# A change to a kernel

A Trainium2 kernel in raw Bass for eight cores. Each change is traced through the code before it is run; then its result is given, and at the end why.

## The inputs

From the reference program:

~~~python
D_MODEL = 1024
BATCH = 8
SEQ = 8192
DEPTH = 4
DEC_BATCH = 32
DEC_SEQ = 64
PAST_LEN = 4096
CHUNK = 64
E_CONV = 1024
G_CONV = 8
E_SGU = 1024
G_SGU = 8
SGU_HEAD = E_SGU // G_SGU
SGU_CHUNK = 128
CONV_W = 3
MIX_WIDTH = E_CONV + E_SGU
IN_COLS = 4 * E_CONV + 3 * E_SGU
EPS = 1e-6
kernel_name = "hymba_shortconv_sgu_streaming_step"
def setup_inputs(seed: int = 0) -> dict:
    key = jax.random.key(seed)
    ks = jax.random.split(key, 16)
    f32 = jnp.float32
    nrm = lambda k, shape, s: jax.random.normal(k, shape, f32) * s
    return {
        "x_prompt": nrm(ks[0], (BATCH, SEQ, D_MODEL), 1.0),
        "x_sample": nrm(ks[1], (DEC_BATCH, DEC_SEQ, D_MODEL), 1.0),
        "state_conv": nrm(ks[2], (DEPTH, DEC_BATCH, CONV_W - 1, E_CONV), 1.0),
        "norm_g": 1.0 + nrm(ks[3], (DEPTH, D_MODEL), 0.02),
        "w_in": nrm(ks[4], (DEPTH, D_MODEL, IN_COLS), D_MODEL ** -0.5),
        "conv_w": nrm(ks[5], (DEPTH, CONV_W, E_CONV), CONV_W ** -0.5),
        "sg_ln_g": 1.0 + nrm(ks[6], (DEPTH, E_SGU), 0.02),
        "sg_ln_b": nrm(ks[7], (DEPTH, E_SGU), 0.02),
        "sg_w": nrm(ks[8], (DEPTH, G_SGU, SGU_CHUNK, SGU_CHUNK), 0.5 * SGU_CHUNK ** -0.5),
        "sg_b": 1.0 + nrm(ks[9], (DEPTH, G_SGU, SGU_CHUNK), 0.1),
        "out_g_conv": 1.0 + nrm(ks[10], (DEPTH, E_CONV), 0.02),
        "out_g_sgu": 1.0 + nrm(ks[11], (DEPTH, E_SGU), 0.02),
        "w_out": nrm(ks[12], (DEPTH, MIX_WIDTH, D_MODEL), 0.5 * MIX_WIDTH ** -0.5),
        "final_g": 1.0 + nrm(ks[13], (D_MODEL,), 0.02),
    }
~~~

## The kernel

This version passes the check below. Parts that the changes do not touch are left out, as marked.

~~~python
import numpy as np
from contextlib import ExitStack
import concourse.bass as bass
import concourse.mybir as mybir
from concourse.bass_utils import run_bass_kernel_spmd
F32 = mybir.dt.float32
BF16 = mybir.dt.bfloat16
F16 = mybir.dt.float16
AF = mybir.ActivationFunctionType
ALU = mybir.AluOpType
D = 1024
DEPTH = 4
EPS = 1e-6
N_CORES = 8
# ... lines 15 to 17 left out
HT = 384
T = 2 * HT
NTB = 6
NSLOT = 8
NPAIR = 28
NOUT = 5
NUNIT = NPAIR + NOUT
UW = 3584
C_CW, C_OGA, C_OGB, C_LNG, C_LNB = 0, 96, 128, 160, 192
C_GAIN = 224
C_TOT = 224 + 16 * DEPTH
class Buf:
    def __init__(self, idx, ap, prev):
        self.idx, self.ap, self.prev = idx, ap, prev
        self.last = {}
        self.dmas = []
    def __call__(self, *parts):
        return [(self, p) for p in parts]
    def note(self, eng, i, is_dma):
        if is_dma:
            self.dmas.append(i)
        else:
            self.last[eng] = i
    def users(self):
        got = set(self.last.values()) | set(self.dmas)
        return got if got else set(self.prev)
class Prog:
    ENGS = ("pe", "act", "dve", "pool", "sp")
# ... lines 46 to 52 left out
    def add(self, eng, fn, reads=(), writes=(), dma=None, ndma=1):
        i = len(self.ops)
        deps = set()
        for r in list(reads) + list(writes):
            if isinstance(r, tuple):
                deps |= r[0].prev
                r[0].note(eng, i, dma is not None)
        for r in reads:
            if r in self.lw:
                deps.add(self.lw[r])
        for w in writes:
            if w in self.lw:
                deps.add(self.lw[w])
            deps.update(self.rd.get(w, ()))
        deps.discard(i)
        for r in reads:
            self.rd.setdefault(r, []).append(i)
        for w in writes:
            self.lw[w] = i
            self.rd[w] = []
        op = dict(id=i, eng=eng, fn=fn, deps=deps, dma=dma, sig=None, need=False,
                  pos=len(self.eng_ops[eng]))
        if dma is not None:
            dma = dma + ("@sw" if eng == "pool" else "@hw")
            op["dma"] = dma
            self.dma_cnt[dma] = self.dma_cnt.get(dma, 0) + ndma
            op["sig"] = (dma, 16 * self.dma_cnt[dma])
        self.ops.append(op)
        self.eng_ops[eng].append(op)
        return i
    def finalize(self):
        for op in self.ops:
            waits = []
            for d in sorted(op["deps"]):
# ... lines 87 to 90 left out
                waits.append(d)
# ... lines 92 to 102 left out
    def emit(self, nc, sems):
        def run(e):
            def body(eng):
                waited = {}
                for op in self.eng_ops[e]:
# ... lines 108 to 114 left out
                    if op["dma"] is not None:
                        for ins in r:
                            ins.then_inc(sems[op["dma"]], 16)
                    elif op["need"]:
                        r.then_inc(sems[("eng", e)], 1)
# ... lines 120 to 129 left out
def build_nc(NT=64, DEPTH=DEPTH):
    nc = bass.Bass("TRN2", target_bir_lowering=False)
    def din(name, shape):
        return nc.dram_tensor(name, list(shape), F32, kind="ExternalInput").ap()
    def dout(name, shape):
        return nc.dram_tensor(name, list(shape), F32, kind="ExternalOutput").ap()
    TS = NSEQ_S * LS
    NBLK = NT + TS // 128
    NTI = NBLK // NTB
# ... lines 139 to 142 left out
    wd = din("wu", [DEPTH, NPAIR, 128, 2048])
    wod = din("wo", [DEPTH, 128, 32 * 512])
    cstd = din("cst", [128, C_TOT])
    gnd = din("gn", [2, D])
    sgwd = din("sg_w", [DEPTH, 128, 8, 128])
    sgbd = din("sg_b", [DEPTH, 1024])
    lngd = din("sg_ln_g", [DEPTH, D])
    lnbd = din("sg_ln_b", [DEPTH, D])
    yp = dout("yp", [NT * 128, D])
    ys = dout("ys", [TS, D])
    ncp = dout("ncp", [128, DEPTH * 8 * 2])
    ncs = dout("ncs", [128, DEPTH * 8 * 8])
    nvo = dout("nv", [DEPTH, TS, D])
    wsc = nc.dram_tensor("wsc", [DEPTH, NPAIR, 128, UW], F16, kind="Internal").ap()
    wos = nc.dram_tensor("wos", [DEPTH, 128, 32 * 512], BF16, kind="Internal").ap()
    xsc = nc.dram_tensor("xsc", [NBLK * 128, D], F32, kind="Internal").ap()
    xnsc = nc.dram_tensor("xnsc", [NBLK * 128, D], F16, kind="Internal").ap()
    cur = [(nc.sbuf_base + 63) // 64 * 64]
    def sb(name, shape, dtype, at=None):
        nbytes = int(np.prod(shape[1:])) * (4 if dtype == F32 else 2)
        off = cur[0] if at is None else at
        if at is None:
            cur[0] += (nbytes + 63) // 64 * 64
        return nc.alloc_sbuf_tensor_at(name, list(shape), dtype, offset=off)[:]
# ... lines 167 to 180 stand in the diff
    sq_at = cur[0]
    SQ = sb("sq", [128, NSQ, 2, T], BF16)
    SQH = sb("sqh", [128, NSQ, 2 * T], F16, at=sq_at)
# ... lines 184 to 190 stand in the diff
    GN = sb("gnb", [128, 1024], F32)
    BNST = sb("bnst", [128, NTB, 2, 6], F32)
    MV = sb("mv", [128, NTB, 4], F32)
    RS = sb("rs", [128, 2, 8], F32)
    MH = sb("mh", [128, 8], F32)
    SS = sb("ss", [128, 8], F32)
    FT = sb("ft", [128, NF, 2 * FW], F32)
    assert cur[0] <= nc.sbuf_top, (cur[0], nc.sbuf_top)
    nc.alloc_sbuf_tensor("arena", [128, (cur[0] - nc.sbuf_base + 3) // 4], F32)
    PS = nc.alloc_psum_tensor("bank", [128, 8, 512], F32)[:]
    P = Prog()
    f_free = [(i, frozenset()) for i in range(NF)]
    def falloc():
        i, prev = f_free.pop(0)
        return Buf(i, FT[:, i, :], prev)
    def ffree(b):
        f_free.append((b.idx, frozenset(b.users())))
# ... lines 208 to 214 left out
    def cc(col):
        return CST[:, col:col + 1]
    steps = [(l, t) for l in range(DEPTH) for t in range(NTI)]
    NS = len(steps)
# ... lines 219 to 221 left out
    def out_chunks(u):
        c0 = (u - NPAIR) * 7
# ... lines 224 to 231 left out
    def emit_wload(n):
# ... lines 233 to 242 left out
        c0, nch = out_chunks(u)
# ... lines 244 to 249 left out
    def first_unit(n):
        u, sl = n, n % NSLOT
        if u < NPAIR:
            combos(WR[:, sl, :], wres(sl))
            P.add("sp", lambda eng: [eng.dma_start(out=wsc[0, u], in_=WR[:, sl, :])], reads=wres(sl),
                  writes=[f"wsc0_{u}"], dma=f"wst{sl}")
        else:
            c0, nch = out_chunks(u)
            P.add("sp", lambda eng: [eng.dma_start(out=wos[0, :, c0 * 512:(c0 + nch) * 512], in_=WRB[:, sl, 0:nch * 512])],
                  reads=wres(sl), writes=[f"wos0_{u}"], dma=f"wst{sl}")
    def raw_upto(n):
        while raw_next[0] < min(n, NUNIT):
# ... lines 262 to 266 left out
    prep = dict(layer=None, todo=[], pend=[], n=0)
    def prep_begin(l):
        prep.update(layer=l, todo=list(range(NPAIR)), pend=[])
    def prep_gain():
        l = prep["layer"]
        if l is None or not prep["pend"] or prep["pend"][0][2]:
            return
# ... lines 274 to 287 stand in the diff
        if l is None:
            return
        if prep["pend"]:
            u, k, _ = prep["pend"].pop(0)
            res = [f"st{k}_{p}" for p in range(7)]
            combos(ST[:, k, :], res)
            P.add("sp", lambda eng, u=u, k=k: [eng.dma_start(out=wsc[l, u], in_=ST[:, k, :])], reads=res,
                  writes=[f"wsc{l}_{u}"], dma=f"stst{k}")
    def prep_fetch():
        l = prep["layer"]
        if l is not None and prep["todo"] and len(prep["pend"]) < NST:
            u = prep["todo"].pop(0)
            k = prep["n"] % NST
            prep["n"] += 1
# ... lines 302 to 310 stand in the diff
        c0, nch = out_chunks(u)
        P.add("pool", lambda eng: [eng.dma_start(out=wos[l, :, c0 * 512:(c0 + nch) * 512], in_=wod[l, :, c0 * 512:(c0 + nch) * 512])],
              writes=[f"wos{l}_{u}"], dma=f"wo{u}")
    def layer_loads(l):
        par = l % 2
        P.add("pool", lambda eng: [eng.dma_start(out=WMT[:, par, :, :], in_=sgwd[l])], writes=[f"wmt{par}"], dma=f"wmtl{par}")
    def bias_load(l):
        P.add("pool", lambda eng: [eng.dma_start(out=GBP, in_=sgbd[l:l + 1, :].broadcast_to([128, 1024]))],
              writes=["gbp"], dma="gbpl")
    def layer_prep(l):
        par = l % 2
        P.add("dve", lambda eng: eng.memset(WMT[64:128, par, :, 0:64], 0.0), reads=[f"wmt{par}"], writes=[f"wmt{par}"])
        for h in range(2):
            b = 6 + h
            P.add("pe", lambda eng, b=b, h=h: eng.matmul(
                PS[:, b, :], ONE1, WMT[:, par, h * 4:(h + 1) * 4, :], start=True, stop=True),
                reads=[f"wmt{par}", "one"], writes=[f"ps{b}"])
            for gi in range(4):
                g = h * 4 + gi
                P.add("dve", lambda eng, b=b, g=g, gi=gi: eng.scalar_tensor_tensor(
                    out=GBP[:, g * 128:(g + 1) * 128], in0=PS[:, b, gi * 128:(gi + 1) * 128],
                    scalar=cc(C_LNB + l * 8 + g), in1=GBP[:, g * 128:(g + 1) * 128], op0=ALU.mult, op1=ALU.add),
                    reads=[f"ps{b}", "cst", "gbp"], writes=[f"gbp"])
    def sample_loads(l):
        P.add("pool", lambda eng: [
            eng.dma_start(out=WMS[0:64, :, 0:64], in_=sgwd[l, 0:64, :, 0:64]),
            eng.dma_start(out=WMS[64:128, :, 64:128], in_=sgwd[l, 0:64, :, 0:64])],
            writes=["wms"], dma="wmsl", ndma=2)
    def gain_load(l, eng="pool"):
        P.add(eng, lambda eng: [eng.dma_start(out=GN, in_=gnd[l:l + 1, :].broadcast_to([128, 1024]))],
              writes=["gn"], dma="gnl")
    def src_rows(gb):
        return xp[gb * 128:(gb + 1) * 128, :] if gb < NT else xs[(gb - NT) * 128:(gb - NT + 1) * 128, :]
    def dst_rows(gb):
        return yp[gb * 128:(gb + 1) * 128, :] if gb < NT else ys[(gb - NT) * 128:(gb - NT + 1) * 128, :]
    def x_load(l, gb, eng="sp"):
        b = falloc()
        src = src_rows(gb) if l == 0 else xsc[gb * 128:(gb + 1) * 128, :]
        P.add(eng, lambda eng: [eng.dma_start(out=b.ap[:, 0:1024], in_=src)], reads=[f"xd{gb}"] if l else [],
              writes=b(0), dma=f"fl{b.idx}{eng}")
# ... lines 351 to 359 stand in the diff
        xap = b.ap[:, 0:1024]
        tap, tres = xt(k)
        P.add("act", lambda eng: eng.activation(out=tap, in_=xap, func=AF.Square, scale=1.0 / 32.0,
                                                accum_out=SS[:, si:si + 1]),
              reads=b(0), writes=tres + [f"ss{si}"])
        rsqrt(SS[:, si:si + 1], 1, f"ss{si}")
        return si
    def rms_gain(b, k, si, last=False):
        xap = b.ap[:, 0:1024]
        tap, tres = xt(k)
        out = xap if last else tap
# ... lines 371 to 385 stand in the diff
            P.add("sp", lambda eng, hf=hf: [eng.dma_start_transpose(
                out=XN[:, 2 * hf:2 * hf + 2, :, :].rearrange("p a k t -> p (a k) t"),
                in_=xnsc[r0 + hf * HT:r0 + (hf + 1) * HT, :])],
                reads=[f"xnd{t * NTB + hf * 3 + i}" for i in range(3)], writes=[f"xn{2 * hf}", f"xn{2 * hf + 1}"], dma=f"xnl{hf}")
    def xn_combos():
        for o, a, b, op in ((4, 2, 3, ALU.add), (2, 0, 2, ALU.subtract), (5, 4, 0, ALU.subtract), (6, 1, 5, ALU.subtract)):
            P.add("dve", lambda eng, o=o, a=a, b=b, op=op: eng.tensor_tensor(
                out=XN[:, o, :, :], in0=XN[:, a, :, :], in1=XN[:, b, :, :], op=op),
                reads=[f"xn{a}", f"xn{b}"], writes=[f"xn{o}"])
# ... lines 395 to 398 left out
    def product(it, p, bank, start):
        xo, wp = OPERAND[p]
        if it.kind == "v":
            i, sls = it.i, it.slots
            def mm(eng):
                ins = None
                for k in range(4):
                    ins = eng.matmul(PS[:, bank, :], XN[:, xo, k, i * 128:(i + 1) * 128], WR[:, sls[k], wp * 512:(wp + 1) * 512],
# ... lines 407 to 409 left out
        else:
            sl = it.slot
            def mm(eng):
                ins = None
                for k in range(4):
                    ins = eng.matmul(PS[:, bank, 0:HT], WR[:, sl, wp * 512 + k * 128:wp * 512 + (k + 1) * 128], XN[:, xo, k, :],
# ... lines 416 to 427 left out
        it.x, it.y, it.z = 3 * k, 3 * k + 1, 3 * k + 2
        it.n = 512 if it.kind == "v" else HT
        it.s = falloc()
# ... lines 431 to 454 left out
    def rest(it):
# ... lines 456 to 459 left out
        if it.kind == "v":
            it.d1, it.d2 = falloc(), falloc()
            out1 = it.d1.ap[:, 0:1024].rearrange("p (c t) -> p c t", c=2)
            it.out2, res1, it.res2 = it.d2.ap[:, 512:1024], it.d1(0), it.d2(1)
        else:
            it.d = falloc()
# ... lines 466 to 468 left out
        yz, y = PS[:, it.y:it.y + 2, 0:n], it.y
        s12 = it.s.ap[:, 0:2 * n].rearrange("p (c t) -> p c t", c=2)
        P.add("dve", lambda eng: eng.tensor_tensor(out=out1, in0=yz, in1=s12, op=ALU.add),
              reads=[f"ps{y}", f"ps{y + 1}"] + it.s(0, 1), writes=res1)
    carry = []
    def do_step(s):
        l, t = steps[s]
        par = l % 2
        ubase = s * NUNIT
        last_layer = l == DEPTH - 1
        mixed = t == NTI - 1
        gb0 = t * NTB
        pre = l == 0 and t + 1 < NTI
        def slot(u):
            return (ubase + u) % NSLOT
        def need(u):
            if s == 0:
                raw_upto(u)
        items = []
        for i in range(3):
            it = Item()
            it.kind, it.i, it.slots = "v", i, [slot(k) for k in range(4)]
            it.release = [ubase + k for k in range(4)] if i == 2 else []
            it.need = 4
            items.append(it)
        for m in range(4):
            for q in range(4):
# ... lines 496 to 499 left out
                items.append(it)
# ... lines 501 to 507 left out
        def ln(it, which):
            b = it.d1 if which == 0 else it.d2
            tb = it.i + 3 * which
            gb = gb0 + tb
            rr = b(0) if which == 0 else b(0, 1)
            mvr = f"mv{tb}"
            for half in range(2):
                P.add("dve", lambda eng, half=half: eng.bn_stats(BNST[:, tb, half, :], b.ap[:, half * 512:(half + 1) * 512]),
                      reads=rr, writes=[f"bnst{tb}_{half}"])
            P.add("dve", lambda eng: eng.bn_aggr(MV[:, tb, 0:2], BNST[:, tb, :, :]),
                  reads=[f"bnst{tb}_0", f"bnst{tb}_1"], writes=[mvr])
            rsqrt(MV[:, tb, 1:2], 1, mvr)
            P.add("pool", lambda eng: eng.tensor_scalar(
                out=MV[:, tb, 2:3], in0=MV[:, tb, 0:1], scalar1=MV[:, tb, 1:2], scalar2=-1.0, op0=ALU.mult, op1=ALU.mult),
                reads=[mvr], writes=[mvr])
        def ln_apply(it, which):
            b = it.d1 if which == 0 else it.d2
            tb = it.i + 3 * which
            gb = gb0 + tb
            rr = b(0) if which == 0 else b(0, 1)
            mvr = f"mv{tb}"
            P.add("act", lambda eng: eng.activation(
                out=VN[:, tb, :], in_=b.ap[:, 0:1024], func=AF.Identity, scale=MV[:, tb, 1:2], bias=MV[:, tb, 2:3]),
                reads=rr + [mvr], writes=[f"vn{tb}"])
            if gb >= NT:
                P.add("act", lambda eng: eng.activation(
                    out=b.ap[:, 0:1024], in_=b.ap[:, 0:1024], func=AF.Identity, scale=MV[:, tb, 1:2], bias=MV[:, tb, 2:3]),
# ... lines 535 to 542 stand in the diff
        A = {}
        def a_gate_in(m):
            h, c = A[m]["h"], A[m]["c"]
            if mixed:
                ch = falloc()
                hv = pv(h)
                cv = pv(c)
                o = pv(ch, 0, FW)
                P.add("dve", lambda eng: eng.tensor_tensor(out=o[:, :, 2:514], in0=cv[:, :, 0:512], in1=hv[:, :, 0:512], op=ALU.mult),
                      reads=h(0, 1, 2, 3) + c(0, 1, 2, 3), writes=ch(0))
                for i in range(2):
                    P.add("dve", lambda eng, i=i: eng.tensor_tensor(
                        out=o[:, i, 514:778].rearrange("p (s c) -> p s c", s=NSEQ_S)[:, :, 2:66],
                        in0=cv[:, i, 512:768].rearrange("p (s c) -> p s c", s=NSEQ_S),
                        in1=hv[:, i, 512:768].rearrange("p (s c) -> p s c", s=NSEQ_S), op=ALU.mult),
                        reads=h(0, 1, 2, 3) + c(0, 1, 2, 3), writes=ch(1 + i))
                P.add("pool", lambda eng: eng.tensor_copy(o[:, :, 0:2], PST[:, l, 2 * m:2 * m + 2, :]), reads=[f"pst{l}_{m}"], writes=ch(3))
                for i in range(2):
                    c0 = (l * 8 + 2 * m + i) * 8
# ... lines 562 to 587 left out
        def a_tap(m, i):
            if i == 0:
                A[m]["acc"] = falloc()
            acc, ch = A[m]["acc"], A[m]["ch"]
# ... lines 592 to 597 left out
        def a_conv(m, i):
            acc, ch = A[m]["acc"], A[m]["ch"]
# ... lines 600 to 616 left out
        def square(y, k, i):
            P.add("act", lambda eng: eng.activation(out=SQ[:, k, i, :], in_=pv(y)[:, i, :], func=AF.Square),
                  reads=y(2 * i, 2 * i + 1), writes=[f"sq{k}_{i}"])
        def ycat(y, z, j, col):
            for i in (1, 0):
                P.add("dve", lambda eng, i=i: eng.scalar_tensor_tensor(
                    out=YC[:, j + i, :], in0=pv(y)[:, i, :], scalar=cc(col + i), in1=pv(z)[:, i, :], op0=ALU.mult, op1=ALU.mult),
                    reads=y(0, 1, 2, 3) + z(0, 1, 2, 3) + ["cst"], writes=[f"yc{j + i}"])
            ffree(y)
            ffree(z)
        def sq_add(m, base):
            k = [(base + i) % 4 for i in range(4)]
            for a, b in {1: ((0, 1),), 3: ((2, 3), (0, 2))}.get(m, ()):
                a, b = k[a], k[b]
                P.add("dve", lambda eng, a=a, b=b: eng.tensor_tensor(out=SQ[:, a, :, :], in0=SQ[:, a, :, :], in1=SQ[:, b, :, :], op=ALU.add),
                      reads=[f"sq{x}_{i}" for x in (a, b) for i in range(2)], writes=[f"sq{a}_0", f"sq{a}_1"])
            if m == 3:
# ... lines 634 to 648 stand in the diff
        def mix_mm(g):
            for hf, tbs in ((0, (0, 1, 2, 3)), (1, (4, 5))):
                def mm(eng, hf=hf, tbs=tbs):
                    ins = None
                    for tb in tbs:
                        wm = WMS[:, g, :] if gb0 + tb >= NT else WMT[:, par, g, :]
                        ins = eng.matmul(PS[:, 6 + hf, (tb % 4) * 128:(tb % 4 + 1) * 128], VN[:, tb, g * 128:(g + 1) * 128], wm,
                                         start=True, stop=True)
                    return ins
                P.add("pe", mm, reads=[f"vn{tb}" for tb in tbs] + [f"wmt{par}"] + (["wms"] if mixed else []),
                      writes=[f"ps{6 + hf}"])
        def mix_out(m, i):
            g = 2 * m + i
            if i == 0:
                B[m]["m"] = falloc()
# ... lines 664 to 666 left out
            def stt(out, in0, in1, rb):
                P.add("dve", lambda eng: eng.scalar_tensor_tensor(
                    out=out, in0=in0, scalar=cc(C_LNG + l * 8 + g), in1=in1, op0=ALU.mult, op1=ALU.add),
                    reads=rb + ["gbp", "cst"], writes=mb(2 * i, 2 * i + 1))
            bank = PS[:, 6:8, :].rearrange("p a c -> p (a c)")
            if not mixed:
                stt(o.rearrange("p (b t) -> p b t", b=6), bank[:, 0:768].rearrange("p (b t) -> p b t", b=6),
                    gp.unsqueeze(1).broadcast_to([128, 6, 128]), ["ps6", "ps7"])
            else:
                stt(o[:, 0:512].rearrange("p (b t) -> p b t", b=4), bank[:, 0:512].rearrange("p (b t) -> p b t", b=4),
                    gp.unsqueeze(1).broadcast_to([128, 4, 128]), ["ps6"])
                stt(o[:, 512:768].rearrange("p (b t) -> p b t", b=4), bank[:, 512:768].rearrange("p (b t) -> p b t", b=4),
# ... lines 679 to 720 stand in the diff
                if it.i == 2:
                    apply_next(0)
                elif it.i == 1 and carry:
                    carry.pop(0)()
            elif it.kind == "a":
                if m == 0 and it.q < 2:
                    apply_next(2 + 2 * it.q)
                elif it.q == 0:
                    silu(A[m - 1]["z"], 1)
                elif it.q == 1:
                    square(A[m - 1]["acc"], m - 1, 0)
                elif it.q == 3:
                    a_tap(m, 0)
            elif it.q == 0:
                silu(A[3]["z"] if m == 0 else B[m - 1]["z"], 1)
            elif m == 0:
# ... lines 737 to 739 left out
        def act_second(it):
            m = it.m
            if it.kind == "v":
                if it.i == 2:
                    apply_next(1)
                elif it.i == 0 and carry:
                    carry.pop(0)()
            elif it.kind == "a":
                if m == 0 and it.q < 2:
                    apply_next(3 + 2 * it.q)
                elif it.q == 0:
                    silu(A[m - 1]["z"], 0)
# ... lines 752 to 758 stand in the diff
                silu(A[3]["z"] if m == 0 else B[m - 1]["z"], 0)
            elif m == 0:
                square(A[3]["acc"], 3, 1)
            else:
                square(B[m - 1]["m"], m, 1)
        def vec_early(it):
# ... lines 765 to 767 left out
            elif it.kind == "a" and it.q == 0:
# ... lines 769 to 773 left out
            elif it.kind == "b" and it.q == 0:
# ... lines 775 to 778 left out
                else:
                    B[m] = {}
                    gate(B[m - 1]["u"], B[m - 1]["m"])
        def vec(it):
            m = it.m
# ... lines 784 to 825 stand in the diff
                    ycat(B[m - 1]["m"], B[m - 1]["z"], 8 + 2 * (m - 1), C_OGB + l * 8 + 2 * (m - 1))
        for it in items:
            if it.kind == "v":
                it.m = None
        prev = None
        for it in items:
            need(min(it.need + 2, NPAIR))
# ... lines 833 to 835 left out
            if prev is not None:
                last_sum(prev)
            vec_early(it)
            act_first(it)
            if prev is not None:
                last_product(prev)
            if it.kind == "a" and it.m == 0 and it.q == 0 and t == 0:
# ... lines 843 to 850 stand in the diff
            act_second(it)
            if it.kind == "a":
                A.setdefault(it.m, {})
            vec(it)
            rest(it)
            if it.kind == "a":
                A[it.m]["hcbz"[it.q]] = it.d
            elif it.kind == "b":
# ... lines 859 to 861 left out
        if t == 0 and l + 1 < DEPTH:
            prep_begin(l + 1)
        X = {}
        obank = [6, 7] + [3 - prev.x + i for i in range(3)] + [prev.x + i for i in range(3)]
        on = [0]
        blocks = [(h, 3 * g + i) for g in range(2) for h in range(2) for i in range(3)]
        obk = {}
        def o_mm(i, part):
            h, tb = blocks[i]
            bank = obank[on[0] % 8]
            on[0] += 1
            obk[(i, part)] = bank
            cs = [h * 16 + part * 8 + kk for kk in range(8)]
            def mm(eng):
                ins = None
                for kk, c in enumerate(cs):
                    sl = slot(NPAIR + c // 7)
                    ins = eng.matmul(PS[:, bank, :], YC[:, part * 8 + kk, tb * 128:(tb + 1) * 128],
                                     WRB[:, sl, (c % 7) * 512:(c % 7 + 1) * 512], start=(kk == 0), stop=(kk == 7))
                return ins
            P.add("pe", mm, reads=[f"yc{part * 8 + kk}" for kk in range(8)] +
                  sorted({f"w{slot(NPAIR + c // 7)}_{c % 7}" for c in cs}), writes=[f"ps{bank}"])
        def evac(i, part):
            h, tb = blocks[i]
            bank = obk[(i, part)]
            b = X[tb]
            xh = b.ap[:, h * 512:(h + 1) * 512]
            P.add("dve", lambda eng: eng.scalar_tensor_tensor(
                out=xh, in0=PS[:, bank, :], scalar=RS[:, part, tb:tb + 1], in1=xh, op0=ALU.mult, op1=ALU.add),
                reads=[f"ps{bank}", f"rs{part}"] + b(0), writes=b(0))
# ... lines 892 to 923 stand in the diff
            jobs.append((i, 1))
            if i + LEAD < 12:
                jobs.append((i + LEAD, 0))
        last_use = {}
        for jn, (i, part) in enumerate(jobs):
            for kk in range(8):
                last_use[NPAIR + (blocks[i][0] * 16 + part * 8 + kk) // 7] = jn
        for tb in range(4):
            X[tb] = x_load(l, gb0 + tb)
        for jn, (i, part) in enumerate(jobs):
            o_mm(i, part)
            for u in range(NPAIR, NUNIT):
                if last_use[u] == jn:
                    release_unit(ubase + u)
            if jn == 0:
# ... lines 939 to 945 left out
                    square(B[3]["m"], 0, k)
                ycat(B[3]["m"], B[3]["z"], 14, C_OGB + l * 8 + 6)
                sq_add(2, 1)
                sq_add(3, 1)
                for tb in range(4, NTB):
# ... lines 951 to 978 stand in the diff
            while carry:
                carry.pop(0)()
        if l + 1 < DEPTH:
            if t < NOUT:
                per = 1 if NTI >= NOUT else NOUT
                for u in range(t * per, min(NOUT, (t + 1) * per)):
                    cast_out(l + 1, NPAIR + u)
            if t == NTI - 2:
                layer_loads(l + 1)
            if mixed:
                assert not prep["todo"] and not prep["pend"]
# ... lines 990 to 993 left out
    def pre_out(tb):
        b, k, si = xb[tb]
        rms_gain(b, k, si)
        xn_store(k, tb)
        ffree(b)
    P.add("pool", lambda eng: eng.memset(ONES, 1.0 / 1024.0), writes=["ones"])
    P.add("pool", lambda eng: eng.memset(MH, -0.5), writes=["mh"])
    P.add("pool", lambda eng: eng.memset(ONE1, 1.0), writes=["one"])
    xb = [x_load(0, tb) for tb in range(2)]
    gain_load(0, "sp")
    xb += [x_load(0, tb) for tb in range(2, NTB + 2)]
# ... lines 1005 to 1019 stand in the diff
    bias_load(0)
    P.add("sp", lambda eng: [eng.dma_start(out=SST, in_=scd)], writes=["sst"], dma="scl")
    xn_combos()
    for s in range(NS):
        do_step(s)
    P.add("sp", lambda eng: [eng.dma_start(out=ncp, in_=PST.rearrange("p l j r -> p (l j r)"))],
          reads=[f"pst{l}_{m}" for l in range(DEPTH) for m in range(4)], dma="ncpst")
    P.add("sp", lambda eng: [eng.dma_start(out=ncs, in_=SNEW.rearrange("p l j r -> p (l j r)"))],
          reads=[f"snew{l}_{m}_{i}" for l in range(DEPTH) for m in range(4) for i in range(2)], dma="ncsst")
    P.finalize()
    with ExitStack() as es:
        sems = {}
        for i, s in enumerate(P.sem_names()):
# ... lines 1033 to 1040 left out
def make_in_maps(inputs, NT=64, n_cores=N_CORES):
    g = {k: np.asarray(v, dtype=np.float32) for k, v in inputs.items()}
    win, wout = g["w_in"], g["w_out"]
    depth = win.shape[0]
    wu = np.empty((depth, NPAIR, 128, 4, 512), np.float32)
    wk = win.reshape(depth, 2, 4, 128, 7168)
    QUART = ((0, 0), (1, 0), (1, 1), (0, 1))
    for k in range(4):
        for p, (kh, ch) in enumerate(QUART):
            wu[:, k, :, p, :] = wk[:, kh, k, :, 5120 + ch * 512:5632 + ch * 512]
    def pair(u, c0):
        for p, (kh, ch) in enumerate(QUART):
            blk = wk[:, kh, :, :, c0 + ch * 128:c0 + (ch + 1) * 128]
            wu[:, u, :, p, :] = blk.transpose(0, 2, 1, 3).reshape(depth, 128, 512)
    for m in range(4):
        for q, o in enumerate((0, 2048, 1024, 3072)):
            pair(4 + 4 * m + q, o + m * 256)
        for q, o in enumerate((4096, 6144)):
            pair(20 + 2 * m + q, o + m * 256)
    wo = wout.reshape(depth, 16, 128, 2, 512).transpose(0, 2, 3, 1, 4).reshape(depth, 128, 32 * 512)
    def chan(a):
        return a.reshape(-1, 128).T
    cst = np.concatenate([chan(g[k]) for k in ("conv_w", "out_g_conv", "out_g_sgu", "sg_ln_g", "sg_ln_b")], axis=1)
    gain = g["norm_g"].reshape(depth, 2, 4, 128)
    gain = np.stack([gain[:, kh] for kh, ch in QUART], axis=1).transpose(3, 0, 1, 2).reshape(128, depth * 16)
    cst = np.ascontiguousarray(np.concatenate([cst, gain], axis=1))
    shared = dict(wu=np.ascontiguousarray(wu.reshape(depth, NPAIR, 128, 2048)), wo=np.ascontiguousarray(wo), cst=cst,
                  gn=np.stack([g["norm_g"][0], g["final_g"]]),
                  sg_w=np.ascontiguousarray(g["sg_w"].transpose(0, 3, 1, 2)),
                  sg_b=np.ascontiguousarray(g["sg_b"].reshape(depth, 1024)),
                  sg_ln_g=np.ascontiguousarray(g["sg_ln_g"]), sg_ln_b=np.ascontiguousarray(g["sg_ln_b"]))
    maps = []
    for c in range(n_cores):
        m = dict(shared)
        m["xp"] = np.ascontiguousarray(g["x_prompt"][c, :NT * 128])
        m["xs"] = np.ascontiguousarray(g["x_sample"][NSEQ_S * c:NSEQ_S * (c + 1)].reshape(NSEQ_S * LS, D))
        sc = g["state_conv"][:, NSEQ_S * c:NSEQ_S * (c + 1)].reshape(depth, NSEQ_S, 2, 8, 128)
        m["sc"] = np.ascontiguousarray(sc.transpose(4, 0, 3, 1, 2).reshape(128, depth * 64))
        maps.append(m)
    return maps
def unpack(r, depth=DEPTH):
    yp = r["yp"]
    ys = r["ys"].reshape(NSEQ_S, LS, D)
    ncp = r["ncp"].reshape(128, depth, 8, 2).transpose(1, 3, 2, 0).reshape(depth, 2, D)
    ncs = r["ncs"].reshape(128, depth, 8, NSEQ_S, 2).transpose(1, 3, 4, 2, 0).reshape(depth, NSEQ_S, 2, D)
    nv = r["nv"].reshape(depth, NSEQ_S, LS, D)
    return yp, ys, ncp, ncs, nv
def kernel(x_prompt, x_sample, state_conv, norm_g, w_in, conv_w, sg_ln_g, sg_ln_b,
# ... lines 1089 to 1094 left out
    res = run_bass_kernel_spmd(nc, in_maps, core_ids=list(range(N_CORES)))
# ... lines 1096 to 1109 left out
~~~

## The check

Each version is built for the chip and then run in the instruction-level simulator with its race detector on. The run must end, and the outputs must be finite and agree with the reference within bounds. A version can fail by a data race, a semaphore race, a deadlock, NaN or inf, wrong values, a read of memory that it has not written, or a refusal by the build. The simulator fills memory that was never written with NaN and refuses most reads of bytes that still belong to an earlier tile.

## Change 1, to the kernel above

~~~diff
--- before.py
+++ after.py
@@ -167,14 +167,14 @@
     NF = 8
     FW = 784
     NSQ = 4
-    NST = 1
+    NST = 2
     ONES = sb("ones", [128, 8], BF16)
     ONE1 = sb("one", [128, 128], BF16)
     CST = sb("cst", [128, C_TOT], F32)
     PST = sb("pst", [128, DEPTH, 8, 2], F32)
     SST = sb("sst", [128, DEPTH * 8 * 8], F32)
     SNEW = sb("snew", [128, DEPTH, 8, 8], F32)
-    XT = sb("xtok", [128, 2, 1024], F16)
+    XT = sb("xtok", [128, 1024], F16)
     XN = sb("xn", [128, 7, 4, HT], F16)
     VN = sb("vn", [128, NTB, 1024], BF16)
     YC = sb("ycat", [128, 16, T], BF16)
@@ -184,7 +184,9 @@
     wr_at = cur[0]
     WR = sb("wring", [128, NSLOT, UW], F16)
     WRB = sb("wringb", [128, NSLOT, UW], BF16, at=wr_at)
+    st_at = cur[0]
     ST = sb("stage", [128, NST, UW], F16)
+    LNR = sb("lnrow", [128, NST, UW // 2], F32, at=st_at)
     WMT = sb("wmt", [128, 2, 8, 128], BF16)
     WMS = sb("wms", [128, 8, 128], BF16)
     GBP = sb("gbp", [128, 1024], F32)
@@ -274,14 +276,16 @@
         u, k, _ = prep["pend"][0]
         prep["pend"][0] = (u, k, True)
         c0 = C_GAIN + 16 * l
-        if u < 4:
-            io = ST[:, k, 0:2048].rearrange("p (a c) -> p a c", a=4)
-            gv = CST[:, c0:c0 + 16].rearrange("p (a k) -> p a k", a=4)[:, :, u:u + 1].broadcast_to([128, 4, 512])
-        else:
-            io = ST[:, k, 0:2048].rearrange("p (a c) -> p a c", a=16)
-            gv = CST[:, c0:c0 + 16].unsqueeze(2).broadcast_to([128, 16, 128])
-        res = [f"st{k}_{p}" for p in range(4)]
-        P.add("pool", lambda eng: eng.tensor_tensor(out=io, in0=io, in1=gv, op=ALU.mult), reads=res + ["cst"], writes=res)
+        for kh, (p0, p1) in enumerate(((0, 3), (1, 2))):
+            quad = ST[:, k, 0:2048].rearrange("p (a c) -> p a c", a=4)[:, p0:p1 + 1:p1 - p0, :]
+            for kk in range(4):
+                if u < 4 and kk != u:
+                    continue
+                io = quad if u < 4 else quad[:, :, kk * 128:(kk + 1) * 128]
+                col = c0 + p0 * 4 + kk
+                res = [f"st{k}_{p0}", f"st{k}_{p1}"]
+                P.add("act", lambda eng, io=io, col=col: eng.activation(out=io, in_=io, func=AF.Copy, scale=cc(col)),
+                      reads=res + ["cst"], writes=res)
     def prep_tick():
         prep_gain()
         l = prep["layer"]
@@ -302,9 +306,8 @@
             P.add("pool", lambda eng, u=u, k=k: [eng.dma_start(out=ST[:, k, 0:2048], in_=wd[l, u])],
                   writes=[f"st{k}_{p}" for p in range(7)], dma=f"stl{k}")
             prep["pend"].append((u, k, False))
-    def ticks():
-        prep_tick()
-        for _ in range(-(-(NPAIR + 1) // (3 * (NTI - 1))) - 1):
+    def prep_flush():
+        while prep["layer"] is not None and (prep["todo"] or prep["pend"]):
             prep_fetch()
             prep_tick()
     def cast_out(l, u):
@@ -351,9 +354,9 @@
         return b
     ss_n = [0]
     def xt(k):
-        if k < 2:
-            return XT[:, k, :], [f"xt{k}"]
-        return SQH[:, k - 2, 0:1024], [f"sq{k - 2}_0", f"sq{k - 2}_1"]
+        if k < 0:
+            return XT, ["xt"]
+        return SQH[:, k, 0:1024], [f"sq{k}_0", f"sq{k}_1"]
     def rms_sum(b, k):
         si = ss_n[0] % 8
         ss_n[0] += 1
@@ -371,15 +374,19 @@
         P.add("dve", lambda eng: eng.scalar_tensor_tensor(out=out, in0=xap, scalar=SS[:, si:si + 1], in1=GN,
                                                           op0=ALU.mult, op1=ALU.mult),
               reads=b(0) + [f"ss{si}", "gn"], writes=b(0) if last else tres)
-    def rms_scale(b, k, si):
+    def rms_scale(b, k, si, eng):
         xap = b.ap[:, 0:1024]
         tap, tres = xt(k)
-        P.add("pool", lambda eng: eng.tensor_scalar(out=tap, in0=xap, scalar1=SS[:, si:si + 1], scalar2=None, op0=ALU.mult),
-              reads=b(0) + [f"ss{si}"], writes=tres)
+        if eng == "act":
+            P.add("act", lambda eng: eng.activation(out=tap, in_=xap, func=AF.Copy, scale=SS[:, si:si + 1]),
+                  reads=b(0) + [f"ss{si}"], writes=tres)
+        else:
+            P.add("dve", lambda eng: eng.tensor_scalar(out=tap, in0=xap, scalar1=SS[:, si:si + 1], scalar2=None, op0=ALU.mult),
+                  reads=b(0) + [f"ss{si}"], writes=tres)
     def xn_store(k, gb):
         tap, tres = xt(k)
         P.add("sp", lambda eng: [eng.dma_start(out=xnsc[gb * 128:(gb + 1) * 128, :], in_=tap)],
-              reads=tres, writes=[f"xnd{gb}"], dma=f"xnst{k}")
+              reads=tres, writes=[f"xnd{gb}"], dma=f"xnst{k + 1}")
     def xn_load(t):
         r0 = t * T
         for hf in range(2):
@@ -535,8 +542,8 @@
                     reads=rr + [mvr], writes=rr)
                 for gx, op in ((gbuf[0], ALU.mult), (gbuf[1], ALU.add)):
                     P.add("pool", lambda eng, gx=gx, op=op: eng.tensor_tensor(
-                        out=b.ap[:, 0:1024], in0=b.ap[:, 0:1024], in1=gx.ap[:, 0:1024], op=op),
-                        reads=rr + gx(0), writes=rr)
+                        out=b.ap[:, 0:1024], in0=b.ap[:, 0:1024], in1=gx[0], op=op),
+                        reads=rr + gx[1], writes=rr)
                 P.add("sp", lambda eng: [eng.dma_start(out=nvo[l, (gb - NT) * 128:(gb - NT + 1) * 128, :], in_=b.ap[:, 0:1024])],
                       reads=rr, dma=f"fs{b.idx}")
             ffree(b)
@@ -634,15 +641,16 @@
                 a = k[0]
                 P.add("dve", lambda eng: eng.tensor_tensor(out=SQ[:, a, 0, :], in0=SQ[:, a, 0, :], in1=SQ[:, a, 1, :], op=ALU.add),
                       reads=[f"sq{a}_0", f"sq{a}_1"], writes=[f"sq{a}_0"])
-        def rstd(part, bank, base):
+        def rstd(part, bank, base, col=0):
             def mm(eng):
                 ins = None
                 for tb in range(NTB):
-                    ins = eng.matmul(PS[:, bank, tb:tb + 1], SQ[:, base, 0, tb * 128:(tb + 1) * 128], ONES[:, 0:1],
+                    ins = eng.matmul(PS[:, bank, col + tb:col + tb + 1], SQ[:, base, 0, tb * 128:(tb + 1) * 128], ONES[:, 0:1],
                                      start=True, stop=True)
                 return ins
             P.add("pe", mm, reads=[f"sq{base}_0", "ones"], writes=[f"ps{bank}"])
-            P.add("dve", lambda eng: eng.tensor_copy(RS[:, part, 0:NTB], PS[:, bank, 0:NTB]),
+        def rstd_out(part, bank, col=0):
+            P.add("dve", lambda eng: eng.tensor_copy(RS[:, part, 0:NTB], PS[:, bank, col:col + NTB]),
                   reads=[f"ps{bank}"], writes=[f"rs{part}"])
             rsqrt(RS[:, part, 0:NTB], NTB, f"rs{part}")
         B = {}
@@ -679,42 +687,32 @@
                     gp[:, 0:64].unsqueeze(1).broadcast_to([128, 4, 64]), ["ps7"])
         gbuf = []
         if mixed:
+            prep_flush()
             for src in (lngd, lnbd):
-                b = falloc()
-                P.add("pool", lambda eng, b=b, src=src: [eng.dma_start(out=b.ap[:, 0:1024], in_=src[l:l + 1, :].broadcast_to([128, 1024]))],
-                      writes=b(0), dma=f"fl{b.idx}p")
-                gbuf.append(b)
+                k = len(gbuf)
+                P.add("pool", lambda eng, k=k, src=src: [eng.dma_start(out=LNR[:, k, 0:1024], in_=src[l:l + 1, :].broadcast_to([128, 1024]))],
+                      writes=[f"st{k}_{p}" for p in range(7)], dma=f"stl{k}")
+                gbuf.append((LNR[:, k, 0:1024], [f"st{k}_{p}" for p in range(7)]))
         xpre = {}
+        def pre_at(k):
+            return (gb0 + NTB + k, -1) if k >= 3 else (gb0 + 2 * NTB + k, k + 1)
+        def pre_ok(k):
+            return l == 0 and t + (1 if k >= 3 else 2) < NTI
         def pre_load(k):
-            if pre:
-                xpre[k] = x_load(0, gb0 + NTB + k)
+            if pre_ok(k):
+                xpre[k] = x_load(0, pre_at(k)[0])
         def pre_sum(k):
-            if pre:
-                xpre[k] = (xpre[k], rms_sum(xpre[k], k % 2))
+            if pre_ok(k):
+                xpre[k] = (xpre[k], rms_sum(xpre[k], pre_at(k)[1]))
         def pre_out(k):
-            if pre:
+            if pre_ok(k):
                 b, si = xpre[k]
-                rms_gain(b, k % 2, si)
-                xn_store(k % 2, gb0 + NTB + k)
-                ffree(b)
-        def late_load():
-            if l == 0 and t + 2 < NTI:
-                for k in range(2):
-                    xpre[6 + k] = x_load(0, gb0 + 2 * NTB + k)
-        def late_sum(k):
-            if l == 0 and t + 2 < NTI:
-                xpre[6 + k] = (xpre[6 + k], rms_sum(xpre[6 + k], k))
-        def late_out(k):
-            if l == 0 and t + 2 < NTI:
-                b, si = xpre[6 + k]
-                rms_gain(b, k, si)
-                xn_store(k, gb0 + 2 * NTB + k)
+                gb, xk = pre_at(k)
+                rms_gain(b, xk, si)
+                xn_store(xk, gb)
                 ffree(b)
         def apply_next(n):
             ln_apply(items[n // 2], n % 2)
-            if n == 5:
-                for b in gbuf:
-                    ffree(b)
         def act_first(it):
             m = it.m
             if it.kind == "v":
@@ -752,7 +750,8 @@
                 elif it.q == 1:
                     square(A[m - 1]["acc"], m - 1, 1)
                 elif it.q == 2:
-                    pre_sum(2 + m)
+                    if m > 0:
+                        pre_sum(2 + m)
                 else:
                     a_tap(m, 1)
             elif it.q == 0:
@@ -784,42 +783,42 @@
             if it.kind == "v":
                 if it.i > 0:
                     ln(items[it.i - 1], 1)
-                if it.i == 0:
-                    prep_fetch()
-                elif it.i == 1:
-                    while carry:
+                for _ in range(1 if it.i == 0 else len(carry)):
+                    if carry:
                         carry.pop(0)()
-                else:
-                    prep_gain()
             elif it.kind == "a":
                 if it.q == 0:
                     if m == 0:
                         ln(items[2], 1)
                 elif it.q == 1:
-                    pre_load(2 + m)
                     if m == 0:
-                        ticks()
+                        prep_tick()
                     if m > 0:
                         ycat(A[m - 1]["acc"], A[m - 1]["z"], 2 * (m - 1), C_OGA + l * 8 + 2 * (m - 1))
                 elif it.q == 2:
                     if m > 0:
                         sq_add(m - 1, 0)
                     a_gate_in(m)
+                    if m < 3:
+                        pre_load(3 + m)
                 else:
                     a_conv(m, 0)
-                    pre_out(2 + m)
+                    if m == 0:
+                        prep_fetch()
+                    else:
+                        pre_out(2 + m)
             elif it.q == 0:
                 mix_out(m, 0)
-                if m == 2:
+                if m == 1:
                     prep_fetch()
-                elif m == 3:
-                    prep_gain()
                 if m == 1:
                     sq_add(3, 0)
                 elif m > 1:
                     sq_add(m - 2, 1)
             else:
                 mix_out(m, 1)
+                if m == 1:
+                    rstd_out(0, 7, 256)
                 if m == 0:
                     ycat(A[3]["acc"], A[3]["z"], 6, C_OGA + l * 8 + 6)
                 else:
@@ -843,8 +842,8 @@
                 layer_prep(l)
             if it.kind == "b":
                 mix_mm(2 * it.m + it.q)
-                if it.m == 2 and it.q == 0:
-                    rstd(0, it.y, 0)
+                if it.m == 1 and it.q == 1:
+                    rstd(0, 7, 0, 256)
             sixth(it)
             if prev is not None:
                 last_grab(prev)
@@ -892,32 +891,32 @@
             if part == 0 or h == 0:
                 return
             gb = gb0 + tb
-            k = tb + 2 if tb < 4 else tb - 4
-            def final():
-                si = hold.pop(0)
-                rms_gain(b, k, si, last=True)
-                P.add("sp", lambda eng: [eng.dma_start(out=dst_rows(gb), in_=b.ap[:, 0:1024])], reads=b(0), dma=f"fs{b.idx}")
-                ffree(b)
-            def norm():
+            k = tb % 4
+            si = []
+            def total():
+                si.append(rms_sum(b, k))
+            def scale(eng):
                 if last_layer:
-                    hold.append(rms_sum(b, k))
-                    if later:
-                        later.pop(0)()
-                    later.append(final)
-                    return
-                rms_scale(b, k, rms_sum(b, k))
-                xn_store(k, gb)
+                    rms_gain(b, k, si[0], last=True)
+                    P.add("sp", lambda eng: [eng.dma_start(out=dst_rows(gb), in_=b.ap[:, 0:1024])], reads=b(0), dma=f"fs{b.idx}")
+                else:
+                    rms_scale(b, k, si[0], eng)
+                    xn_store(k, gb)
                 ffree(b)
             if not last_layer:
-                P.add("sp", lambda eng: [eng.dma_start(out=xsc[gb * 128:(gb + 1) * 128, :], in_=b.ap[:, 0:1024])],
-                      reads=b(0), writes=[f"xd{gb}"], dma=f"fs{b.idx}")
+                P.add("act", lambda eng: [eng.dma_start(out=xsc[gb * 128:(gb + 1) * 128, :], in_=b.ap[:, 0:1024])],
+                      reads=b(0), writes=[f"xd{gb}"], dma=f"fa{b.idx}")
             if tb < NTB - 2:
-                norm()
+                total()
+                if later:
+                    later.pop(0)("act")
+                later.append(scale)
             else:
-                carry.append(norm)
-                if last_layer and tb == NTB - 1:
-                    carry.append(lambda: later.pop(0)())
-        hold, later = [], []
+                if later:
+                    later.pop(0)("act")
+                carry.append(total)
+                carry.append(lambda: scale("dve"))
+        later = []
         LEAD = 4
         jobs = [(i, 0) for i in range(LEAD)]
         for i in range(12):
@@ -951,28 +950,37 @@
                     X[tb] = x_load(l, gb0 + tb)
                 if s + 1 < NS:
                     xn_load(steps[s + 1][1])
-                late_load()
+                for k in range(2):
+                    pre_load(k)
             if jn == LEAD - 1:
                 for k in range(LEAD - 1):
                     evac(k, 0)
-                rstd(1, obank[on[0] % 8], 1)
+            elif jn == LEAD:
+                bank = obank[on[0] % 8]
                 on[0] += 1
+                rstd(1, bank, 1)
                 evac(LEAD - 1, 0)
-            elif jn >= LEAD:
+                rstd_out(1, bank)
+            if jn >= LEAD:
                 evac(i, part)
             if part == 1:
-                if i in (1, 9):
-                    ticks()
-                elif i == 4:
+                if i in (0, 3, 8):
+                    prep_gain()
+                if i in (1, 4):
+                    prep_tick()
+                if i in (2, 5):
                     prep_fetch()
-                elif i == 8:
-                    prep_gain()
-                if i in (3, 4):
-                    late_sum(i - 3)
-                if i in (5, 6):
-                    late_out(i - 5)
-                if i == 6 and s + 1 < NS:
-                    xn_combos()
+                if i in (2, 3, 9):
+                    pre_sum({2: 0, 3: 1, 9: 2}[i])
+                if i in (3, 4, 10):
+                    pre_out({3: 0, 4: 1, 10: 2}[i])
+                if i == 5:
+                    pre_load(2)
+                if i == 6:
+                    while later:
+                        later.pop(0)("act")
+                    if s + 1 < NS:
+                        xn_combos()
                 if i == 1 and mixed and l + 1 < DEPTH:
                     bias_load(l + 1)
         if s + 1 == NS:
@@ -1005,15 +1013,17 @@
     P.add("sp", lambda eng: [eng.dma_start(out=CST, in_=cstd)], writes=["cst"], dma="cload")
     for n in range(NSLOT):
         emit_wload(n)
-    for tb in range(NTB + 2):
-        k = (2, 3, 4, 5, 0, 1, 2, 3)[tb]
+    for tb in range(NTB + 3):
+        k = (0, 1, 2, 3, -1, 0, 1, 2, 3)[tb]
         si = rms_sum(xb[tb], k)
         xb[tb] = (xb[tb], k, si)
         if tb > 0:
             pre_out(tb - 1)
+        if tb == 1:
+            xb.append(x_load(0, NTB + 2))
         if tb == NTB:
             xn_load(0)
-    pre_out(NTB + 1)
+    pre_out(NTB + 2)
     P.add("dve", lambda eng: eng.memset(WMS, 0.0), writes=["wms"])
     P.add("dve", lambda eng: eng.memset(PST, 0.0), writes=[f"pst{l}_{m}" for l in range(DEPTH) for m in range(4)])
     layer_loads(0)
~~~

### Trace

1. The hunks, in diff order.
 - Allocation: `NST` goes 1 to 2 and `XT` drops from `[128, 2, 1024]` to `[128, 1024]`. `LNR` (F32) aliases `ST` at `st_at`.
 - `prep_gain` moves from Pool to ACT. `ticks` gives way to `prep_flush`.
 - `xt(k)` now maps k=-1 to `XT` and 0..3 to `SQH`. `rms_scale` runs on ACT or DVE. `xnst{k + 1}` is the new DMA name.
 - `ln_apply` reads `gx[0]` under resources `gx[1]`.
 - `rstd` is split, with part 0 now in bank 7 at column 256.
 - `gbuf` lives in `LNR`. The `pre_*` functions are renumbered.
 - Act and vec placement changes. `norm` becomes `total` and `scale`, and the `xsc` store moves to the ACT queue.
 - The output loop and the preamble are rescheduled.

2. Does `quad` pick the right gain? `p0:p1+1:p1-p0` gives 0:4:3, panels 0 and 3, then 1:3:1, panels 1 and 2. `QUART` gives kh 0, 1, 1, 0, so each pair shares kh. Columns `c0 + p0*4 + kk` are c0+0..3 and c0+4..7. For `u < 4` only kk == u runs, over whole 512-column panels. For u=4 the four kk slices have 128 columns each. The operands are fp16 SBUF with a [128,1] fp32 scale, and ACTIVATE accepts a pointer scale. The values match the old product.

3. Can two stages collide? `prep["n"] % NST` alternates 0, 1 and `len(pend) < 2` bounds the fetches. A third fetch writes `st0_*`, whose store was already listed as a reader. `prep_flush` alternates fetch and tick until both lists are empty, so it ends at build time. The assert `not prep["todo"] and not prep["pend"]` then holds in the mixed step. In the last layer the lists are already empty. That closes.

4. Who writes `LNR` before Pool reads it? The DMA writes `LNR[:, k, 0:1024]` for k=0, 1 and claims `st{k}_0..6`. Row pitch is 1792 × 4 = 7168 bytes, the same as an `ST` row of 3584 × 2, so slot k covers the same bytes. `ln_apply` reads those names. The next fetch comes after `prep_begin`, and writes the same names. The order is kept.

5. Are all xn rows stored? The preamble covers blocks 0..8, with the ninth load added at tb=1 after `pre_out(0)` freed a buffer (eight loads had filled NF=8). Step 0 handles k=3..5 as blocks 9..11, and k=0..2 as blocks 12..14. At t=9 k=3..5 gives blocks 63..65 and k=0..2 is disabled. NBLK=66, so the last row is reached once.

6. Does the FT pool run dry? At jn=0 six X buffers and two prefetches make eight, as `late_load` did before. By i=5 prefetches 0 and 1 are out and X0, X1 are freed through `later`, so `pre_load(2)` finds room. In the A phase at q=3, m=1, the live set is about two prefetches, ch, the b product, the sums and acc, roughly six. The exact frees in the item helpers are left out, but no growth to eight shows, and `gbuf` no longer takes two.

7. Carry order: tb 4 appends total, scale and tb 5 the same. The next step pops total4 in `act_second` of i=0, scale4 in `vec`, total5 in `act_first` of i=1, scale5 in `vec`. `si` is filled before each use. At i=4, 5 and 6 `later` drains tb 0, 1, 2; tb 3 drains at i=10. It is consistent.

8. Bank 7: `mix_mm(3)` writes columns 0..255 there, and `rstd(0, 7, 0, 256)` writes 256..261. `mix_out` reads `bank[:, 0:768]`, bank 7 columns 0..255. The readers are DVE under `ps7`, and the PE write precedes both in the dependency list. `sq_add(3, 0)` at m=1, q=0 precedes the sum. Each matmul is a lone start=True group, so cleared bits hurt nothing. For part 1, `rstd_out` comes before the first `evac(0, 1)`.

9. The `xsc` store on ACT uses `fa{b.idx}`; `b.note` records it, and reuse of the buffer waits on its users. `x_load` reads `xd{gb}`, so DRAM order is by semaphore too.

10. Space. `NST` adds 7168 and `XT` returns 2048, a growth of 5120 bytes. All allocations are printed, in bytes per partition:
 - XN 21504, VN 12288, YC 24576, SQ 12288: 70656.
 - WR 57344, ST 14336: 142336.
 - WMT 4096, WMS 2048, GBP 4096, GN 4096: 156672.
 - FT 8 × 1568 × 4 = 50176: 206848.
 - XT 2048: 208896.
 - CST 1152, PST 256, SST 1024, SNEW 1024: 212352.
 - ONES 64, ONE1 256: 212672.
 - BNST rounded to 320: 212992.
 - MV 128, RS 64, MH 64, SS 64: 213312.

11. Against which limit? The Trainium skill's SBUF page gives 224 KiB active less 16 KiB of DMA-descriptor scratch, about 208 KiB, or 212992 bytes. The old total was 213312 - 5120 = 208192, which fits with 4800 to spare. The new one is 320 bytes over, before any nonzero base. The aliases `SQH`, `WRB` and `LNR` add nothing, and no other buffer shrank. `assert cur[0] <= nc.sbuf_top` would fire, if sbuf_top is exactly that figure; its value is not printed.

12. Weighing: the data flow, buffer counts, bank 7 sharing and carry order all close. What remains is the byte total, 320 over the stated usable space, met while the kernel is being built and so before anything runs. The uncertainty is the approximate limit: a slightly smaller reserve would let the version through, and nothing else found would stop it. The forecast is a refusal by the space assert.

Verdict before the run: the build refuses it (chance of passing: 42 in 100).

### Result

The version was refused by the build.

~~~text
AssertionError: SBUF tensor ft_68 at offset=179648 size=50176 overflows SBUF (229824 > 229376)
  line 1103, in kernel: nc = _get_nc(64)
  line 1049, in _get_nc: _NC_CACHE[NT] = build_nc(NT)
  line 199, in build_nc: FT = sb("ft", [128, NF, 2 * FW], F32)
  line 166, in sb: return nc.alloc_sbuf_tensor_at(name, list(shape), dtype, offset=off)[:]
~~~

## Trying a fix

Steps 10 and 11 found this space fault. FT at 179648 plus 50176 ends at 229824, 448 past 229376; step 10's sums imply a base of 16512. The 7168 bytes for `NST = 2` need room: `XT` can borrow `YC` rows 14 and 15, idle then, under their names.

~~~diff
--- before.py
+++ after.py
@@ -175,8 +175,9 @@
     SST = sb("sst", [128, DEPTH * 8 * 8], F32)
     SNEW = sb("snew", [128, DEPTH, 8, 8], F32)
-    XT = sb("xtok", [128, 1024], F16)
     XN = sb("xn", [128, 7, 4, HT], F16)
     VN = sb("vn", [128, NTB, 1024], BF16)
+    yc_at = cur[0]
     YC = sb("ycat", [128, 16, T], BF16)
+    XT = sb("xtok", [128, 1024], F16, at=yc_at + 14 * T * 2)
     sq_at = cur[0]
     SQ = sb("sq", [128, NSQ, 2, T], BF16)
@@ -356,5 +357,5 @@
     def xt(k):
         if k < 0:
-            return XT, ["xt"]
+            return XT, ["yc14", "yc15"]
         return SQH[:, k, 0:1024], [f"sq{k}_0", f"sq{k}_1"]
     def rms_sum(b, k):
~~~

The end of FT falls by 2048 to 227776, 1600 below the limit. XT is used in the preamble and A phases; `ycat` writes rows 14 and 15 only in the output phase, after the last `xn_store`, and the shared names order both directions. The added waits follow program order. What remains is a second fault hidden by the allocation, likeliest an empty FT pool with two prefetches live, whose left-out frees cannot be counted. Chance of passing: 77 in 100.

The patched version passed the check.

The build and the simulator's check pass, so the patch cures the fault for the check; it was not run on a chip. The feared empty FT pool, a doubt that rested on left-out frees, did not show. "after the last `xn_store`" holds only for stores from `XT`: `SQH` stores come later. `XT` loses its own bytes: its writes wait for earlier readers of rows 14 and 15, and `ycat` waits for its store. The shared bytes need that order.

## Why change 1 failed

The rule is the builder's bound: each tensor placed by offset must end inside the active partition, the 224 KiB that the Trainium skill's SBUF page gives. The starting offset counts too. Before the change the same list ended at 224704 and left 4672 bytes, and that slack alone protected these lines. The net growth of 5120 is larger; `LNR` adds nothing, because it lies over `ST`.

On a chip. The build refuses this version, so no program exists and nothing reaches a chip.

The trace in hindsight. The refusal was forecast rightly. Steps 10 and 11 decided it; the byte sum 213312 in step 10 recounts exactly. Step 11 is off from the builder's figures in three places. "fits with 4800 to spare": the old spare was 4672. "320 bytes over" is right against the 208 KiB figure, "before any nonzero base" as the step says; allocation starts 128 above 16 KiB, so the real overrun was 448. "`assert cur[0] <= nc.sbuf_top` would fire", which the step tied to an unprinted value: the refusal came earlier, inside `alloc_sbuf_tensor_at`, so that assert was never reached. Step 6 rested partly on left-out frees. The patched version passed with the change's staging, prefetch, carry and bank 7 code in place, so no second fault showed in the check.

To carry over. When a change doubles a staging buffer in a nearly full SBUF, add every padded allocation and the starting offset in bytes against the 224 KiB end. Here the swap grew by 5120 with 4672 free.
